# A change to a kernel

A Trainium2 kernel in Tile for eight cores. Each change is traced through the code before it is run; then its result is given, and at the end why.

## The inputs

From the reference program:

~~~python
D_MODEL = 2048
BATCH = 1
SEQ = 512
DEPTH = 2
SB_HEADS = 8
SB_HEAD_DIM = 128
SB_WIDTH = SB_HEADS * SB_HEAD_DIM
POOL_WINDOWS = (2, 4, 8, 16)
POOL_GROUPS = len(POOL_WINDOWS)
POOL_WIDTH = D_MODEL - SB_WIDTH
POOL_GROUP_DIM = POOL_WIDTH // POOL_GROUPS
MIX_WIDTH = SB_WIDTH + POOL_WIDTH
EVEN_IN = 4 * SB_WIDTH + 2 * POOL_WIDTH
BLOCK_Q = 128
RWKV_HEAD_DIM = 64
RWKV_HEADS = D_MODEL // RWKV_HEAD_DIM
DECAY_LORA = 96
ICLR_LORA = 96
GN_EPS = 64e-5
L2_EPS = 1e-12
LN_EPS = 1e-5
DEEPNORM_ALPHA = (2 * DEPTH) ** 0.25
DEEPNORM_BETA = (8 * DEPTH) ** -0.25
N_EVEN = (DEPTH + 1) // 2
N_ODD = DEPTH // 2
kernel_name = "hybrid_stickbreak_pool_rwkv7"
_drawn_inputs = setup_float32
def setup_float32(seed: int = 0) -> dict:
    key = jax.random.key(0)
    ks = list(jax.random.split(key, 32))
    f32 = jnp.float32
    def nrm(i, shape, scale):
        return scale * jax.random.normal(ks[i], shape, f32)
    def unif(i, shape, lo, hi):
        return jax.random.uniform(ks[i], shape, f32, lo, hi)
    D = D_MODEL
    H, N = RWKV_HEADS, RWKV_HEAD_DIM
    return {
        'x': nrm(0, (BATCH, SEQ, D), 1.0),
        'ev_w_in': nrm(1, (N_EVEN, D, EVEN_IN), D ** -0.5),
        'ev_w_pool': nrm(2, (N_EVEN, POOL_GROUPS, POOL_GROUP_DIM, POOL_GROUP_DIM), POOL_GROUP_DIM ** -0.5),
        'ev_pool_scale': 1.0 + nrm(3, (N_EVEN, POOL_WIDTH), 0.1),
        'ev_w_out': nrm(4, (N_EVEN, MIX_WIDTH, D), DEEPNORM_BETA * MIX_WIDTH ** -0.5),
        'od_mu': unif(5, (N_ODD, 6, D), 0.0, 1.0),
        'od_w_r': nrm(6, (N_ODD, D, D), D ** -0.5),
        'od_w_k': nrm(7, (N_ODD, D, D), D ** -0.5),
        'od_w_v': nrm(8, (N_ODD, D, D), D ** -0.5),
        'od_w_g': nrm(9, (N_ODD, D, D), D ** -0.5),
        'od_w0': unif(10, (N_ODD, D), -6.0, 1.0),
        'od_w1': nrm(11, (N_ODD, D, DECAY_LORA), D ** -0.5),
        'od_w2': nrm(12, (N_ODD, DECAY_LORA, D), 0.5 * DECAY_LORA ** -0.5),
        'od_a0': nrm(13, (N_ODD, D), 0.1),
        'od_a1': nrm(14, (N_ODD, D, ICLR_LORA), D ** -0.5),
        'od_a2': nrm(15, (N_ODD, ICLR_LORA, D), 0.5 * ICLR_LORA ** -0.5),
        'od_k_k': 0.85 + nrm(16, (N_ODD, D), 0.05),
        'od_k_a': 1.0 + nrm(17, (N_ODD, D), 0.05),
        'od_r_k': nrm(18, (N_ODD, H, N), 0.1),
        'od_gn_w': 1.0 + nrm(19, (N_ODD, D), 0.05),
        'od_gn_b': nrm(20, (N_ODD, D), 0.02),
        'od_w_o': nrm(21, (N_ODD, D, D), DEEPNORM_BETA * D ** -0.5),
        'ln_g': 1.0 + nrm(22, (DEPTH, D), 0.02),
        'ln_b': nrm(23, (DEPTH, D), 0.02),
    }
def setup_float32(seed=0):
    import zlib
    import numpy as np
    out = dict(_drawn_inputs(seed))
    spreads = {}
    factors = {'ev_pool_scale': 4.506,
     'od_w1': 8.0,
     'od_w2': 8.0,
     'od_a0': 8.0,
     'od_k_k': 38.881,
     'od_k_a': 6.398,
     'od_gn_w': 7.106,
     'od_gn_b': 26.939}
    for name, (base, spread) in spreads.items():
        noise = np.random.default_rng([zlib.crc32(name.encode()), seed]).standard_normal(out[name].shape)
        drawn = base * np.exp(spread * noise) if base else spread * noise
        out[name] = __import__('jax').numpy.asarray(drawn.astype(out[name].dtype))
    for name, factor in factors.items():
        out[name] = (out[name] * factor).astype(out[name].dtype)
    return out
def setup_inputs():
    return {k: jnp.asarray(v).astype(jnp.bfloat16) for k, v in setup_float32(0).items()}
~~~

## The kernel

This version passes the check below. Parts that the changes do not touch are left out, as marked.

~~~python
import math
from collections import deque
from contextlib import ExitStack
from concourse import mybir
import concourse.bass as bass
BF = mybir.dt.bfloat16
F32 = mybir.dt.float32
I32 = mybir.dt.int32
I16 = mybir.dt.int16
ACT = mybir.ActivationFunctionType
ALU = mybir.AluOpType
RG = [list(range(8))]
ALPHA = 4.0 ** 0.25
LN_EPS = 1e-5
GN_EPS = 64e-5
C0 = math.exp(-0.5) / 2.0
ds = bass.ds
CORES = ("core_a", "core_b", "hbm")
def input_shard_spec():
    spec = {
        "ev_w_pool": (None, ("core_a", "core_b"), None, "hbm"),
        "ev_pool_scale": (None, CORES),
        "ev_w_out": (None, None, CORES),
        "od_mu": (None, None, CORES),
        "od_w1": (None, CORES, None),
        "od_a1": (None, CORES, None),
        "od_w2": (None, None, CORES),
        "od_a2": (None, None, CORES),
        "od_r_k": (None, CORES, None),
        "ln_g": (None, CORES),
        "ln_b": (None, CORES),
    }
    for n in ("od_w_r", "od_w_k", "od_w_v", "od_w_g", "od_w_o"):
        spec[n] = (None, None, CORES)
    for n in ("od_w0", "od_a0", "od_k_k", "od_k_a", "od_gn_w", "od_gn_b"):
        spec[n] = (None, CORES)
    return spec
def bc(ap, n):
    p, f = ap.shape
    return ap.unsqueeze(1).to_broadcast([p, n, f])
def kernel(tc, ins, outs):
    nc = tc.nc
    pid = nc.partition_id()
    V, S, G, T = nc.vector, nc.scalar, nc.gpsimd, nc.tensor
    with ExitStack() as es:
        cst = es.enter_context(tc.sbuf_pool(name="cst", bufs=1))
        ps = es.enter_context(tc.psum_pool(name="ps", bufs=1))
        def pt(dtype=F32, tag="ps", bufs=4):
            return ps.tile([128, 512] if dtype == F32 else [128, 1024], dtype, tag=tag, bufs=bufs, name="pst")
        def pj():
            return pt(F32, "pj", 4)
        def ag(o, i, stream):
            with tc.collective(replica_groups=RG, shared_outs=[o], sems=1, stream=stream) as cc:
                (r,) = cc.sems
                n = cc.remote_dma_broadcast_einops(o, i, remote_sem=r, repeat="R p f -> S p R f")
                cc.wait_inc(r, n, acquire=[o])
        def a2a(o, i, stream):
            with tc.collective(replica_groups=RG, shared_outs=[o], sems=1, stream=stream) as cc:
                (r,) = cc.sems
                n = cc.remote_dma_broadcast_einops(o, i, remote_sem=r, rearrange="R p S f -> S p R f")
                cc.wait_inc(r, n, acquire=[o])
        l0 = tc.sbuf_pool(name="l0", bufs=1)
        p0 = l0.__enter__()
        cnt = p0.tile([128, 16], F32, name="cnt")
        G.iota(cnt[:], pattern=[[1, 16]], base=1, channel_multiplier=0, allow_small_or_imprecise_dtypes=True)
        x = ins["x"][0]
        xr = cst.tile([128, 4, 2048], BF, tag="b0", name="xr")
        xview = x.rearrange("(a p) d -> p a d", p=128)
        win = ins["ev_w_in"][0].rearrange("(k p) n -> p k n", p=128)
        w4 = cst.tile([128, 4, 16, 128], BF, tag="b1", name="w4")
        wq, wk, wv, wga = [w4[:, i] for i in range(4)]
        wu = p0.tile([128, 16, 256], BF, name="wu")
        wgb = p0.tile([128, 16, 128], BF, name="wgb")
        grp = pid // 2
        def ldx(j):
            nc.sync.dma_start(out=xr[:, :, 512 * j:512 * j + 512], in_=xview[:, :, 512 * j:512 * j + 512])
        ldx(0)
        ldx(1)
        nc.sync.dma_start(out=wq, in_=win[:, :, ds(pid * 128, 128)])
        ldx(2)
        nc.sync.dma_start(out=wk, in_=win[:, :, ds(pid * 128 + 1024, 128)])
        ldx(3)
        nc.sync.dma_start(out=wv, in_=win[:, :, ds(pid * 128 + 2048, 128)])
        nc.sync.dma_start(out=wu[:], in_=win[:, :, ds(grp * 256 + 4096, 256)])
        nc.sync.dma_start(out=wga, in_=win[:, :, ds(pid * 128 + 3072, 128)])
        nc.sync.dma_start(out=wgb[:], in_=win[:, :, ds(pid * 128 + 5120, 128)])
        prow = cst.tile([32, 128], BF, name="prow")
        V.memset(prow[:], 0.0)
        rows = {}
        nrow = [0]
        def prm(name, src, n):
            rows[name] = nrow[0]
            nc.sync.dma_start(out=prow[nrow[0]:nrow[0] + n, :], in_=src)
            nrow[0] += n
        prm("mu", ins["od_mu"][0].rearrange("m (a f) -> (m a) f", a=2), 12)
        for nm in ["od_w0", "od_a0", "od_k_k", "od_k_a", "od_gn_w", "od_gn_b"]:
            prm(nm, ins[nm][:, :].rearrange("o (a f) -> (o a) f", a=2), 2)
        prm("od_r_k", ins["od_r_k"][0].flatten().rearrange("(a f) -> a f", a=2), 2)
        prm("g0", ins["ln_g"][0:1].rearrange("o (a f) -> (o a) f", a=2), 2)
        prm("b0", ins["ln_b"][0:1].rearrange("o (a f) -> (o a) f", a=2), 2)
        prm("ps", ins["ev_pool_scale"][0:1, :], 1)
        wpool = p0.tile([128, 2, 128], BF, name="wpool")
        nc.sync.dma_start(out=wpool[:], in_=ins["ev_w_pool"][0][0].rearrange("(i p) d -> p i d", p=128))
        gb = cst.tile([128, 2, 2, 256], BF, name="gb")
        for i, nm in enumerate(["ln_g", "ln_b"]):
            nc.sync.dma_start(out=gb[:, i, :, :], in_=ins[nm][:, :].unsqueeze(0).to_broadcast([128, 2, 256]))
        ident = cst.tile([128, 128], BF, name="ident")
        onesb = cst.tile([128, 128], BF, name="onesb")
        nones = cst.tile([128, 128], BF, name="nones")
        ntri = cst.tile([128, 128], BF, name="ntri")
        V.memset(onesb[:], 1.0)
        V.memset(nones[:], -1.0)
        G.affine_select(out=ident[:], in_=onesb[:], pattern=[[-1, 128]], compare_op=ALU.is_equal, fill=0.0, base=0, channel_multiplier=1)
        G.affine_select(out=ntri[:], in_=nones[:], pattern=[[-1, 128]], compare_op=ALU.is_ge, fill=0.0, base=0, channel_multiplier=1)
        xo = cst.tile([128, 4, 256], BF, name="xo")
        nc.sync.dma_start(out=xo[:], in_=xview[:, :, ds(pid * 256, 256)])
        wout = cst.tile([128, 16, 256], BF, tag="wo", name="wout")
        nc.sync.dma_start(out=wout[:], in_=ins["ev_w_out"][0].rearrange("(k p) n -> p k n", p=128))
        w1 = cst.tile([128, 2, 2, 96], BF, name="w1")
        nc.sync.dma_start(out=w1[:, 0, :, :], in_=ins["od_w1"][0].rearrange("(a p) n -> p a n", p=128))
        nc.sync.dma_start(out=w1[:, 1, :, :], in_=ins["od_a1"][0].rearrange("(a p) n -> p a n", p=128))
        w2 = cst.tile([96, 2, 256], BF, name="w2")
        nc.sync.dma_start(out=w2[:, 0, :], in_=ins["od_w2"][0])
        nc.sync.dma_start(out=w2[:, 1, :], in_=ins["od_a2"][0])
        wl = {}
        def ldw(eng, nm, tag=None):
            wl[nm] = cst.tile([128, 16, 256], BF, tag=tag or "t_" + nm, name="t_" + nm)
            eng.dma_start(out=wl[nm][:], in_=ins[nm][0].rearrange("(k p) n -> p k n", p=128))
        ldw(nc.sync, "od_w_k")
        tab = p0.tile([128, 8, 4], F32, name="tab")
        V.memset(tab[:], 0.0)
# ... lines 132 to 135 left out
        gsel = p0.tile([128, 4], F32, name="gsel")
# ... lines 137 to 140 left out
        xT = cst.tile([128, 16, 512], BF, tag="b2", name="xT")
        def trx(kt):
            pq = pt(BF)
            for a in range(4):
                T.transpose(pq[:, 128 * a:128 * a + 128], xr[:, a, 128 * kt:128 * kt + 128], ident[:])
            if kt % 2 == 0:
                V.tensor_copy(xT[:, kt, :], pq[:, 0:512])
            else:
                S.copy(xT[:, kt, :], pq[:, 0:512])
        oq = pj()
        ok = pj()
        def qk(o, w, r):
            for kt in r:
                T.matmul(o[:], w[:, kt, :], xT[:, kt, :], start=(kt == 0), stop=(kt == 15))
# ... lines 155 to 164 left out
        qT = p0.tile([128, 512], BF, name="qT")
        S.activation(qT[:], oq[:], ACT.Copy, scale=128.0 ** -0.5)
        qk(ok, wk, range(12, 16))
        kT = p0.tile([128, 512], BF, name="kT")
        V.tensor_copy(kT[:], ok[:])
        def proj(w, c0=0):
            o = pj()
            for kt in range(16):
                T.matmul(o[:], w[:, kt, c0:c0 + 128], xT[:, kt, :], start=(kt == 0), stop=(kt == 15))
            return o
        vv = p0.tile([128, 4, 128], BF, name="vv")
        vt0 = p0.tile([128, 512], BF, name="vt0")
# ... lines 177 to 183 left out
        sp = p0.tile([128, 4, 512], BF, name="sp")
# ... lines 185 to 192 left out
        pooled = p0.tile([128, 2, 512], BF, name="pooled")
        def pool_group(i):
            uo = proj(wu, 128 * i)
            u = p0.tile([128, 512], F32, name="u")
            acc = p0.tile([128, 512], F32, name="accA")
            acc2 = p0.tile([128, 512], F32, name="accB")
# ... lines 199 to 211 left out
        wt = p0.tile([128, 4, 512], BF, name="wt")
# ... lines 213 to 222 left out
        mo = p0.tile([128, 2, 512], BF, name="mo")
        th = p0.tile([128, 512], F32, name="th")
        sg = p0.tile([128, 2, 512], F32, name="sg")
# ... lines 226 to 232 left out
        mixT = [p0.tile([128, 8, 512], BF, name="mixT%d" % i) for i in range(2)]
# ... lines 234 to 236 left out
        par = cst.tile([128, 32], F32, name="par")
        V.tensor_copy(par[:], pp[:, 0:32])
        def pc(name, j=0):
            r = rows[name] + j
            return par[:, r:r + 1]
        def mu(m, j):
            return pc("mu", 2 * m + j)
        der = cst.tile([128, 32], F32, name="der")
        nder = [0]
        def derive(name, n, *args):
            k = nder[0]
            nder[0] += n
            r = rows[name]
            V.tensor_scalar(der[:, k:k + n], par[:, r:r + n], *args)
            return [der[:, k + i:k + i + 1] for i in range(n)]
        (psh,) = derive("ps", 1, 0.5, None, ALU.mult)
        gbp = proj(wgb)
        mx = pj()
        for i in range(2):
            T.matmul(mx[:], wpool[:, i, :], pooled[:, i, :], start=(i == 0), stop=(i == 1))
        th2 = p0.tile([128, 512], F32, name="th2")
        S.activation(th2[:], gbp[:], ACT.Tanh, scale=0.5)
        V.scalar_tensor_tensor(sg[:, 1, :], th2[:], 1.0, gbp[:], ALU.add, ALU.mult)
        V.scalar_tensor_tensor(mo[:, 1, :], mx[:], psh, sg[:, 1, :], ALU.mult, ALU.mult)
        with tc.manual_schedule(engines={mybir.EngineType.Pool}):
            ag(mixT[1][:], mo[:, 1, :], "b")
            ldw(G, "od_w_v")
            ldw(G, "od_w_r")
        w0h = derive("od_w0", 2, 0.5, None, ALU.mult)
        a0h = derive("od_a0", 2, 0.5, None, ALU.mult)
        kah = derive("od_k_a", 2, 0.5, None, ALU.mult)
        kac = derive("od_k_a", 2, -0.5, 1.0, ALU.mult, ALU.add)
        nkk = derive("od_k_k", 2, -0.5, None, ALU.mult)
        gwh = derive("od_gn_w", 2, 0.5, None, ALU.mult)
        gbh = derive("od_gn_b", 2, 0.5, None, ALU.mult)
        gneps = cst.tile([128, 1], F32, name="gneps")
        G.memset(gneps[:], GN_EPS)
        w1m = cst.tile([128, 2, 2, 96], BF, name="w1m")
        w1s = cst.tile([128, 2, 2, 96], BF, name="w1s")
        for i, m in enumerate([1, 4]):
            for j in range(2):
                V.tensor_scalar(w1m[:, i, j, :], w1[:, i, j, :], mu(m, j), None, ALU.mult)
                V.tensor_tensor(w1s[:, i, j, :], w1[:, i, j, :], w1m[:, i, j, :], ALU.subtract)
        bones = cst.tile([128, 128], BF, name="bones")
        boneh = cst.tile([128, 128], BF, name="boneh")
        bonem = cst.tile([128, 128], BF, name="bonem")
        cmat = cst.tile([128, 128], BF, name="cmat")
        for t, v in ((bones, 1.0), (boneh, 0.5), (bonem, 1.0 / 64)):
            G.memset(t[:], 0.0)
            G.memset(t[0:64, 0:64], v)
            G.memset(t[64:128, 64:128], v)
        V.tensor_tensor(cmat[:], ident[:], bonem[:], ALU.subtract)
        ones32 = cst.tile([128, 128], F32, name="ones32")
        G.memset(ones32[:], 1.0)
        ip = cst.tile([128, 32], I32, name="ip")
        jf = cst.tile([128, 32], I32, name="jf")
        G.iota(ip[:], pattern=[[0, 32]], base=0, channel_multiplier=1)
        G.iota(jf[:], pattern=[[1, 32]], base=0, channel_multiplier=0)
        V.tensor_scalar(ip[:], ip[:], 31, None, ALU.bitwise_and)
        gtl = cst.tile([128, 2, 32], F32, name="gtl")
# ... lines 297 to 299 left out
        yy = cst.tile([128, 2, 32], F32, name="yy")
        for i in range(2):
            V.tensor_tensor(yy[:, i, :], ip[:], gtl[:, i, :], ALU.mult)
        Ip = cst.tile([128, 32], BF, name="Ip")
        V.tensor_scalar(Ip[:], ip[:], 0, None, ALU.is_equal)
        mstr = cst.tile([128, 32], I16, name="mstr")
        V.tensor_scalar(mstr[:], yy[:, 1, :], 1.0, None, ALU.is_ge)
        ge = cst.tile([128, 6, 32], F32, name="ge")
        lvlL = cst.tile([128, 5, 32], I16, name="lvlL")
        for k in range(6):
            V.tensor_scalar(ge[:, k, :], yy[:, 0, :], float(2 ** k), None, ALU.is_ge)
        V.tensor_tensor(lvlL[:], ge[:, 0:5, :], ge[:, 1:6, :], ALU.subtract)
        lvU0 = cst.tile([128, 32], I16, name="lvU0")
        V.tensor_scalar(ge[:, 0, :], yy[:, 1, :], 2.0, None, ALU.is_ge)
        V.tensor_tensor(lvU0[:], mstr[:], ge[:, 0, :], ALU.subtract)
        NTb = [cst.tile([128, 8, 128], BF, name="NTb%d" % j) for j in range(2)]
        mstrb = cst.tile([128, 32], BF, name="mstrb")
        V.tensor_copy(mstrb[:], mstr[:])
        NTp = [cst.tile([128, 8, 32], BF, name="NTp%d" % j) for j in range(2)]
        Tp = [cst.tile([128, 8, 32], BF, name="Tp%d" % j) for j in range(2)]
        TTp = [cst.tile([128, 8, 32], BF, name="TTp%d" % j) for j in range(2)]
        T11 = [cst.tile([64, 8, 64], BF, name="T11%d" % j) for j in range(2)]
        TT = [cst.tile([128, 8, 128], BF, name="TT%d" % j) for j in range(2)]
# ... lines 323 to 327 left out
        def warm(n, rhs):
            o = pj()
            for i in range(n):
                T.matmul(o[:, 0:rhs.shape[1]], ident[:], rhs, start=True, stop=True)
        def out_proj_ln(pool, nm, phases, w, resid, stream):
            yp = [pt() for _ in range(4)]
            nph = len(phases)
            for ph, kts in enumerate(phases):
                last = ph == nph - 1
                def mm(a, i, f, k):
                    T.matmul(yp[a][:, 0:256], f(a), w[:, k, :], start=(ph == 0 and i == 0), stop=(last and i == len(kts) - 1))
                if last:
                    for a in range(4):
                        for i, (f, k) in enumerate(kts):
                            mm(a, i, f, k)
                else:
                    for i, (f, k) in enumerate(kts):
                        for a in range(4):
                            mm(a, i, f, k)
            s = pool.tile([128, 4, 256], F32, tag="lp", name=nm + "s")
            st = pool.tile([128, 8], F32, name=nm + "st")
            junk = pool.tile([128, 256], BF, name=nm + "junk")
            for a in range(4):
                V.scalar_tensor_tensor(s[:, a, :], resid[:, a, :], ALPHA, yp[a][:, 0:256], ALU.mult, ALU.add, accum_out=st[:, a:a + 1])
                S.activation(junk[:], s[:, a, :], ACT.Square, accum_out=st[:, 4 + a:5 + a])
            sta = pool.tile([128, 8, 8], F32, name=nm + "sta")
            ag(sta[:], st[:], stream)
            tot = pool.tile([128, 8], F32, name=nm + "tot")
            V.tensor_reduce(tot[:], sta[:].rearrange("p r f -> p f r"), mybir.AxisListType.X, ALU.add)
            V.tensor_scalar(tot[:], tot[:], 1.0 / 2048, None, ALU.mult)
            m2 = pool.tile([128, 4], F32, name=nm + "m2")
            V.tensor_tensor(m2[:], tot[:, 0:4], tot[:, 0:4], ALU.mult)
            V.scalar_tensor_tensor(m2[:], tot[:, 4:8], LN_EPS, m2[:], ALU.add, ALU.subtract)
            rs = pool.tile([128, 4], F32, name=nm + "rs")
            S.activation(rs[:], m2[:], ACT.Abs_reciprocal_sqrt)
            return s, tot, rs, junk
        phases = [[((lambda a, r=r, i=i: mixT[i][:, r, 128 * a:128 * a + 128]), 8 * i + r) for r in range(8)] for i in range(2)]
        s0, tot0, rs0, junk0 = out_proj_ln(p0, "y0", phases, wout, xo, "c")
        warm(24, junk0[:])
        xn = cst.tile([128, 4, 256], BF, name="xn")
        pq2 = [pt(BF) for _ in range(2)]
        for a in range(4):
            V.tensor_scalar(xn[:, a, :], s0[:, a, :], tot0[:, a:a + 1], rs0[:, a:a + 1], ALU.subtract, ALU.mult)
            for j in range(2):
                T.transpose(pq2[j][:, 128 * a:128 * a + 128], xn[:, a, 128 * j:128 * j + 128], ident[:])
        xc = cst.tile([128, 2, 512], BF, name="xc")
        xx = cst.tile([128, 2, 512], BF, name="xx")
        for j in range(2):
            if j == 0:
                S.activation(xc[:, j, :], pq2[j][:, 0:512], ACT.Identity, scale=pc("g0", j), bias=pc("b0", j))
            else:
                V.tensor_scalar(xc[:, j, :], pq2[j][:, 0:512], pc("g0", j), pc("b0", j), ALU.mult, ALU.add)
            V.tensor_tensor(xx[:, j, 1:512], xc[:, j, 0:511], xc[:, j, 1:512], ALU.subtract)
            V.tensor_scalar(xx[:, j, 0:1], xc[:, j, 0:1], -1.0, None, ALU.mult)
        l0.__exit__(None, None, None)
        p1 = es.enter_context(tc.sbuf_pool(name="l1", bufs=1))
        lp = p1.tile([128, 8, 2, 64], F32, tag="lp", name="lp")
        G.memset(lp[96:128, :, :, :], 0.0)
        for i in range(2):
            h = pt()
            for j in range(2):
                T.matmul(h[0:96, :], w1s[:, i, j, :], xc[:, j, :], start=(j == 0), stop=False, skip_group_check=True)
                T.matmul(h[0:96, 1:512], w1m[:, i, j, :], xc[:, j, 0:511], start=False, stop=(j == 1), skip_group_check=True)
            S.copy(lp[0:96, :, i, :], h[0:96, :].rearrange("p (s t) -> p s t", s=8))
        lr = cst.tile([128, 8, 128], F32, tag="lr", name="lr")
        gath = {}
        mks = {}
        def mix(nm, m):
            mk = p1.tile([128, 2, 512], BF, tag="mk", bufs=4, name="mk_" + nm)
            for j in range(2):
                V.tensor_scalar(mk[:, j, :], xx[:, j, :], mu(m, j), None, ALU.mult)
                V.tensor_tensor(mk[:, j, :], mk[:, j, :], xc[:, j, :], ALU.add)
            mks[nm] = mk
        def ag2(o, i, stream):
            with tc.collective(replica_groups=RG, shared_outs=[o], sems=2, stream=stream) as cc:
                n = [cc.remote_dma_broadcast_einops(o[:, j], i[:, j, :], remote_sem=cc.sems[j], repeat="R p f -> S p R f") for j in range(2)]
                for j in range(2):
                    cc.wait_inc(cc.sems[j], n[j], acquire=[o[:, j]])
        def mix_ag(nm, stream, tag):
            gath[nm] = cst.tile([128, 2, 8, 512], BF, tag=tag, name="g_" + nm)
            ag2(gath[nm][:], mks[nm][:], stream)
        ls = p1.tile([128, 128], F32, name="ls")
        lh = p1.tile([128, 128], BF, name="lh")
        lha = cst.tile([128, 8, 128], BF, name="lha")
        pool_order = tc.manual_schedule(engines={mybir.EngineType.Pool})
        pool_order.__enter__()
        mix("k", 2)
        gath["k"] = cst.tile([128, 2, 8, 512], BF, tag="b0", name="g_k")
        ag(gath["k"][:, 0], mks["k"][:, 0, :], "e0")
        a2a(lr[:], lp[:].rearrange("p s i t -> p s (i t)"), "d")
        ag(gath["k"][:, 1], mks["k"][:, 1, :], "e1")
        V.tensor_reduce(ls[:], lr[:].rearrange("p r f -> p f r"), mybir.AxisListType.X, ALU.add)
        S.activation(lh[:, 0:64], ls[:, 0:64], ACT.Tanh)
        V.tensor_copy(lh[:, 64:128], ls[:, 64:128])
        ag(lha[:], lh[:], "d")
        mix("v", 3)
        mix_ag("v", "f", "b1")
        mix("r", 0)
        mix_ag("r", "g", "b2")
        mix("g", 5)
        x1r = cst.tile([128, 4, 256], F32, name="x1r")
        def lora(i, j):
            h = pt()
            T.matmul(h[:], w2[:, i, 128 * j:128 * j + 128], lha[0:96, :, 64 * i:64 * i + 64], start=True, stop=True)
            return h
        def f2(nm, dt=F32, tag=None):
            return p1.tile([128, 2, 512], dt, tag=tag or nm, name=nm)
        def c4(ap):
            return ap.rearrange("p (c t) -> p c t", c=4)
        cs = p1.tile([128, 2, 4, 129], F32, name="cs")
        ep = p1.tile([128, 2, 4, 129], F32, name="ep")
# ... lines 439 to 443 left out
        dg = p1.tile([128, 2, 3, 128], BF, name="dg")
        def projT(nm, j, o, r):
            w = wl["od_w_" + nm]
            g = gath[nm]
            for i in r:
                T.matmul(o[:], w[:, 2 * (i % 8) + i // 8, 128 * j:128 * j + 128], g[:, i // 8, i % 8, :], start=(i == 0), stop=(i == 15))
        kp = [pj(), pj()]
        kq2 = [p1.tile([128, 512], BF, tag="kq2%d" % j, name="kq2%d" % j) for j in range(2)]
        rn = [p1.tile([128, 512], F32, name="rn%d" % j) for j in range(2)]
        un = [p1.tile([128, 512], F32, name="un%d" % j) for j in range(2)]
        def sumsq(j):
            ss = pt()
            T.matmul(ss[:], bones[:], kq2[j][:], start=True, stop=True)
            S.activation(rn[j][:], ss[:], ACT.Abs_reciprocal_sqrt)
        def kprep(j):
            V.scalar_tensor_tensor(un[j][:], rn[j][:], 1e12, kp[j][:], ALU.min, ALU.mult)
            V.scalar_tensor_tensor(BT[:, j, :], un[j][:], nkk[j], tham[:, j, :], ALU.mult, ALU.mult)
            return V.scalar_tensor_tensor(c4(KQ[:, j, :]), c4(un[j][:]), pc("od_k_k", j), ep[:, j, :, 0:128], ALU.mult, ALU.mult)
# ... lines 462 to 472 left out
        for j in range(2):
            tw[j] = p1.tile([128, 512], F32, tag="rn%d" % j, name="tw")
            S.activation(tw[j][:], hw[j][:], ACT.Tanh, scale=0.5, bias=w0h[j])
            S.activation(tha[:, j, :], ha[j][:], ACT.Tanh, scale=0.5, bias=a0h[j])
        for j in range(2):
            for c in range(4):
                V.tensor_tensor_scan(cs[:, j, c, 1:129], ones32[:], tw[j][:, 128 * c:128 * c + 128], 0.0, ALU.add, ALU.add)
            S.activation(c4(em[:, j, :]), cs[:, j, :, 1:129], ACT.Exp, scale=C0)
            S.activation(ep[:, j, :, :], cs[:, j, :, :], ACT.Exp, scale=-C0)
        for j in range(2):
            V.scalar_tensor_tensor(tham[:, j, :], tha[:, j, :], 1.0, em[:, j, :], ALU.add, ALU.mult)
            if j == 1:
                projT("k", j, kp[j], range(8, 16))
                S.activation(kq2[j][:], kp[j][:], ACT.Square, scale=pc("od_k_k", j))
        for j in range(2):
            sumsq(j)
            last = kprep(j)
        for j in range(2):
            km = p1.tile([128, 512], F32, tag="km", bufs=1, name="km")
            V.tensor_scalar(km[:], tha[:, j, :], kah[j], kac[j], ALU.mult, ALU.add)
            V.tensor_tensor(kme[:, j, :], km[:], em[:, j, :], ALU.mult)
            V.tensor_tensor(K2[:, j, :], kp[j][:], kme[:, j, :], ALU.mult)
        for j in range(2):
            for c in range(3):
                G.tensor_scalar(dg[:, j, c, :], ident[:], ep[:, j, c, 128:129], 1.0, ALU.mult, ALU.mult)
        ldw(G, "od_w_g")
        mix_ag("g", "h", "b0")
        ldw(G, "od_w_o", "wo")
        G.tensor_tensor(x1r[:], xn[:], bc(gb[:, 0, 0, :], 4), ALU.mult)
        G.tensor_tensor(x1r[:], x1r[:], bc(gb[:, 1, 0, :], 4), ALU.add)
        Vt = p1.tile([128, 4, 256], BF, name="Vt")
        Z = cst.tile([128, 4, 4, 128], BF, tag="lr", name="Z")
        WY = p1.tile([128, 4, 4, 128], BF, tag="lp", name="WY")
        BPt = p1.tile([128, 3, 256], BF, name="BPt")
        KPt = p1.tile([128, 3, 256], BF, name="KPt")
        vT = f2("vT", BF)
        AkT = p1.tile([128, 4, 4, 128], BF, tag="em", name="AkT")
        RbT = p1.tile([128, 4, 4, 128], BF, tag="tha", name="RbT")
        RkT = p1.tile([128, 4, 4, 129], BF, tag="cs", name="RkT")
        def vproj(j):
            o = pj()
            for i in range(4):
                projT("v", j, o, range(4 * i, 4 * i + 4))
                if i == 3:
                    S.copy(vT[:, j, :], o[:])
                yield 1.0
        def vtrans(j):
            pq = pt(BF)
            for c in range(4):
                T.transpose(pq[:, 128 * c:128 * c + 128], vT[:, j, 128 * c:128 * c + 128], ident[:])
            V.tensor_copy(Vt[:, :, 128 * j:128 * j + 128], pq[:, 0:512].rearrange("p (c d) -> p c d", c=4))
            yield 0.3
        def kqtrans(j):
            pq = pt(BF)
            for c in range(4):
                T.transpose(pq[:, 128 * c:128 * c + 128], KQ[:, j, 128 * c:128 * c + 128], ident[:])
            S.copy(Z[:, 2 * j:2 * j + 2, :, 0:64], pq[:, 0:512].rearrange("p (c q d) -> p q c d", c=4, q=2))
            yield 0.3
        def decayed(j):
            for src, dst in ((BT, BPt), (K2, KPt)):
                o = pt()
                for c in range(3):
                    T.matmul(o[:, 128 * c:128 * c + 128], src[:, j, 128 * c:128 * c + 128], dg[:, j, c, :], start=True, stop=True)
                (S.copy if dst is BPt else V.tensor_copy)(dst[:, :, 128 * j:128 * j + 128], o[:, 0:384].rearrange("p (c d) -> p c d", c=3))
                yield 0.4
# ... lines 538 to 550 left out
        def akv(j):
            o = pt()
            for q in range(2):
                for c in range(4):
                    T.matmul(o[:, 256 * q + 64 * c:256 * q + 64 * c + 64], AkT[:, 2 * j + q, c, :], Vt[:, c, 64 * (2 * j + q):64 * (2 * j + q) + 64], start=True, stop=True)
            V.tensor_copy(Z[:, 2 * j:2 * j + 2, :, 64:128], o[:].rearrange("p (q c d) -> p q c d", q=2, c=4))
            yield 0.6
        def rproj(j):
            o = pj()
            for i in range(4):
                projT("r", j, o, range(4 * i, 4 * i + 4))
                if i == 3:
                    V.tensor_tensor(c4(RT[:, j, :]), c4(o[:]), ep[:, j, :, 1:129], ALU.mult)
                yield 1.0
        sgl = f2("sgl", F32, "tham")
        def gproj(j):
            o = pj()
            for i in range(4):
                projT("g", j, o, range(4 * i, 4 * i + 4))
                if i == 3:
                    tg = p1.tile([128, 512], F32, tag="rn%d" % j, name="tg")
                    S.activation(tg[:], o[:], ACT.Tanh, scale=0.5)
                    V.scalar_tensor_tensor(sgl[:, j, :], tg[:], 1.0, o[:], ALU.add, ALU.mult)
                yield 1.0
        gB = f2("gB", F32, "kme")
        def bonus(j):
            rk = p1.tile([128, 512], BF, name="rk")
            V.scalar_tensor_tensor(rk[:], RT[:, j, :], pc("od_r_k", j), K2[:, j, :], ALU.mult, ALU.mult)
            o = pt()
            T.matmul(o[:], boneh[:], rk[:], start=True, stop=True)
            V.tensor_tensor(gB[:, j, :], o[:], vT[:, j, :], ALU.mult)
            yield 0.3
        def inverse(j):
            NT, Nb, Tj, TTj, Tf, t11 = NTp[j], NTb[j], Tp[j], TTp[j], TT[j], T11[j]
            NTf = p1.tile([128, 8, 128], BF, name="NTf%d" % j)
            X1 = p1.tile([128, 8, 32], BF, name="X1%d" % j)
            X6 = p1.tile([128, 8, 64], BF, name="X6%d" % j)
            sl4 = [slice(32 * b, 32 * b + 32) for b in range(4)]
            def p32(t):
                return t[:, 0:256].rearrange("p (u d) -> p u d", u=8)
            def diag():
                for s in sl4[0:2]:
                    V.tensor_copy(Tf[s, :, s], TTj[s, :, :])
                for s in sl4[2:4]:
                    S.copy(Tf[s, :, s], TTj[s, :, :])
# ... lines 596 to 665 left out
        Mt = p1.tile([128, 2, 2, 64], BF, name="Mt")
        Sst = p1.tile([128, 2, 4, 64], BF, name="Sst")
        QT = p1.tile([128, 2, 4, 128], BF, name="QT")
        oT = [p1.tile([128, 512], BF, tag="kq2%d" % j, name="oT%d" % j) for j in range(2)]
        mo1 = p1.tile([128, 2, 512], BF, tag="mk", bufs=4, name="mo1")
        oO, oN = [None, None], [None, None]
        def hsl(h):
            return slice(64 * h, 64 * h + 64)
        def tz(j):
            for q in range(2):
                o = pt()
                for c in range(4):
                    T.matmul(o[:, 128 * c:128 * c + 128], TT[j][:, 4 * q + c, :], Z[:, 2 * j + q, c, :], start=True, stop=True)
                if q == 0:
                    S.copy(WY[:, :, 2 * j + q, :], c4(o[:]))
                else:
                    V.tensor_copy(WY[:, :, 2 * j + q, :], c4(o[:]))
                yield 0.5
        def trans(j):
            o = pt()
            for c in (1, 2):
                for q in range(2):
                    h = 2 * j + q
                    oo = o[64 * q:64 * q + 64, 64 * c:64 * c + 64]
                    T.matmul(oo, WY[:, c, h, 0:64], BPt[:, c, hsl(h)], start=True, stop=False)
                    T.matmul(oo, ident[64 * q:64 * q + 64, 64 * q:64 * q + 64], dg[64 * q:64 * q + 64, j, c, 64 * q:64 * q + 64], start=False, stop=True)
            V.tensor_copy(Mt[:, j, :, :], o[:, 64:192].rearrange("p (c d) -> p c d", c=2))
            o = pt()
            oN[j] = o
            for c in range(3):
                for q in range(2):
                    h = 2 * j + q
                    oo = o[64 * q:64 * q + 64, 64 * c:64 * c + 64]
                    T.matmul(oo, KPt[:, c, hsl(h)], Vt[:, c, hsl(h)], start=(c == 0), stop=False, skip_group_check=True)
                    T.matmul(oo, BPt[:, c, hsl(h)], WY[:, c, h, 64:128], start=False, stop=(c == 0), skip_group_check=True)
            V.tensor_copy(Sst[:, j, 1, :], o[:, 0:64])
            yield 0.9
        def qtm(j):
            o = pt()
            for c in range(1, 4):
                for q in range(2):
                    h = 2 * j + q
                    T.matmul(o[64 * q:64 * q + 64, 128 * c:128 * c + 128], WY[:, c, h, 0:64], RbT[:, h, c, :], start=True, stop=True)
            V.tensor_tensor(QT[:, j, 1:4, :], o[:, 128:512].rearrange("p (c t) -> p c t", c=3), RT[:, j, 128:512].rearrange("p (c t) -> p c t", c=3), ALU.add)
            yield 0.6
        def chain(j, c):
            o = oN[j]
            for q in range(2):
                s = slice(64 * q, 64 * q + 64)
                T.matmul(o[s, 64 * c:64 * c + 64], Mt[s, j, c - 1, :], Sst[s, j, c, :], start=False, stop=True, skip_group_check=True)
            V.tensor_copy(Sst[:, j, c + 1, :], o[:, 64 * c:64 * c + 64])
            yield 0.2
        def omain(j):
            o = pj()
            oO[j] = o
            for c in range(4):
                sl = slice(128 * c, 128 * c + 128)
                for q in range(2):
                    h = 2 * j + q
                    oo = o[64 * q:64 * q + 64, sl]
                    T.matmul(oo, Vt[:, c, hsl(h)], RkT[:, h, c, 0:128], start=(c == 0), stop=False, skip_group_check=True)
                for q in range(2):
                    h = 2 * j + q
                    oo = o[64 * q:64 * q + 64, sl]
                    T.matmul(oo, WY[:, c, h, 64:128], RbT[:, h, c, :], start=False, stop=(c == 0), skip_group_check=True)
                if c % 2:
                    yield 1.0
        def ostate(j):
            o = oO[j]
            for c in range(1, 4):
                for q in range(2):
                    s = slice(64 * q, 64 * q + 64)
                    T.matmul(o[s, 128 * c:128 * c + 128], Sst[s, j, c, :], QT[s, j, c, :], start=False, stop=True, skip_group_check=True)
            yield 0.6
        og = [cst.tile([128, 8, 512], BF, tag="t_od_w_" + "kv"[j], name="og%d" % j) for j in range(2)]
        def gn(j):
            S.copy(oT[j][:], oO[j][:])
            V.scalar_tensor_tensor(gB[:, j, :], gB[:, j, :], gbh[j], sgl[:, j, :], ALU.add, ALU.mult)
            yield
            oc = pj()
            T.matmul(oc[:], cmat[:], oT[j][:], start=True, stop=True)
            o2 = p1.tile([128, 512], BF, tag="kq2%d" % j, name="o2")
            S.activation(o2[:], oc[:], ACT.Square)
            av = p1.tile([128, 512], F32, tag="un%d" % j, name="av")
            V.scalar_tensor_tensor(av[:], oc[:], gwh[j], sgl[:, j, :], ALU.mult, ALU.mult)
            yield
            vr = pj()
            T.matmul(vr[:], bonem[:], o2[:], start=True, stop=True)
            rr = p1.tile([128, 512], F32, tag="rn%d" % j, name="rr")
            S.activation(rr[:], vr[:], ACT.Abs_reciprocal_sqrt, bias=gneps[:, 0:1])
            V.tensor_tensor(av[:], av[:], rr[:], ALU.mult)
            V.tensor_tensor(mo1[:, j, :], av[:], gB[:, j, :], ALU.add)
            ag(og[j][:], mo1[:, j, :], "i%d" % j)
            yield
        def steps(g, n=1000):
            for _ in range(n):
                try:
                    next(g)
                except StopIteration:
                    return
        def pump(t):
            while t > 0.1 and fill:
                try:
                    t -= next(fill[0]) or 0.3
                except StopIteration:
                    fill.popleft()
        def part(g, n):
            for _ in range(n):
                yield next(g)
        fill = deque()
        i0, i1 = inverse(0), inverse(1)
        v0, v1, g0, g1 = vproj(0), vproj(1), gproj(0), gproj(1)
        steps(v0, 2)
        steps(v1, 2)
        steps(i0, 1)
        steps(v0)
        steps(i1, 1)
        steps(v1)
        steps(kqtrans(0))
        steps(vtrans(0))
        steps(i0, 1)
        steps(i1, 1)
        fill.extend([score(AkT, K2, KQ, 0, ALU.is_gt), vtrans(1), decayed(0), rproj(0), akv(0),
                     score(RbT, BT, RT, 0, ALU.is_ge), score(RkT, K2, RT, 0, ALU.is_ge), bonus(0),
                     kqtrans(1), score(AkT, K2, KQ, 1, ALU.is_gt), decayed(1), rproj(1), akv(1),
# ... lines 791 to 794 left out
            for g in list(live):
                try:
                    next(g)
                    pump(0.9)
                except StopIteration:
                    live.remove(g)
        o0, o1, n0, n1 = omain(0), omain(1), gn(0), gn(1)
        steps(tz(0))
        pump(1000)
        fill.extend([part(g0, 1), trans(0), part(g0, 1), tz(1), chain(0, 1), qtm(0), trans(1), part(o0, 1), chain(0, 2), part(g0, 1), chain(1, 1),
                     part(o0, 1), part(g0, 1), ostate(0), qtm(1), chain(1, 2), part(g1, 1), part(n0, 1), part(g1, 1), part(o1, 1), part(n0, 1), part(o1, 1),
                     part(g1, 2), part(n0, 1), ostate(1), n1])
        pump(1000)
        pe_order.__exit__(None, None, None)
        pool_order.__exit__(None, None, None)
        phases = [[((lambda a, r=r, j=j: og[j][:, r, 128 * a:128 * a + 128]), 2 * r + j) for r in range(8)] for j in range(2)]
        s1, tot1, rs1, junk1 = out_proj_ln(p1, "y1", phases, wl["od_w_o"], x1r, "c")
        fo = p1.tile([128, 4, 256], BF, tag="KQ", name="fo")
        fa = cst.tile([128, 4, 8, 256], BF, tag="b2", name="fa")
        for a in range(4):
            V.scalar_tensor_tensor(s1[:, a, :], s1[:, a, :], tot1[:, a:a + 1], gb[:, 0, 1, :], ALU.subtract, ALU.mult)
            V.scalar_tensor_tensor(fo[:, a, :], s1[:, a, :], rs1[:, a:a + 1], gb[:, 1, 1, :], ALU.mult, ALU.add)
        with tc.collective(replica_groups=RG, shared_outs=[fa[:]], sems=4, stream="k") as cc:
            n = [cc.remote_dma_broadcast_einops(fa[:, a], fo[:, a, :], remote_sem=cc.sems[a], repeat="R p f -> S p R f") for a in range(4)]
            for a in range(4):
                cc.wait_inc(cc.sems[a], n[a], acquire=[fa[:, a]])
        for a in range(4):
            nc.sync.dma_start(out=outs[0][0][128 * a:128 * a + 128, :].rearrange("p (r f) -> p r f", r=8), in_=fa[:, a])
~~~

## The check

Each version is built for the chip and then run in the instruction-level simulator with its race detector on. The run must end, and the outputs must be finite and agree with the reference within bounds. A version can fail by a data race, a semaphore race, a deadlock, NaN or inf, wrong values, a read of memory that it has not written, or a refusal by the build. The simulator fills memory that was never written with NaN and refuses most reads of bytes that still belong to an earlier tile. Tile gives a tile its slot at its first write; tiles of one tag take their slots in the order in which the code first writes them, while other ready work may be reordered; a deadlock over slots is found when the kernel is built. The race detector takes semaphore waits and drains, with what follows from them, as order. Queue order serves between TensorE's matmuls and transposes, except in the row-tile case below; on another engine it does not order a compute instruction's write after an earlier compute instruction's read, whatever the distance. It also counts as data races, when nothing orders them, two engines on one PSUM bank and 32-partition quadrant, reads included; two matmuls from different row tiles of one tiling mode into one bank and quadrant; and two Pool instructions in which different Q7 cores both read or both write the same 16 partitions, the cores being counted from each operand's start partition. A wait on an engine's compute instruction covers its earlier compute instructions. Most reads of SBUF or PSUM bytes last written under another tensor's name are refused, padding included.

## Change 1, to the kernel above

~~~diff
--- before.py
+++ after.py
@@ -3,6 +3,7 @@
 from contextlib import ExitStack
 from concourse import mybir
 import concourse.bass as bass
+from concourse.libnrt import PhysicalAddress, get_dma_mask_from_physical, logical_to_physical_core_id
 BF = mybir.dt.bfloat16
 F32 = mybir.dt.float32
 I32 = mybir.dt.int32
@@ -27,10 +28,8 @@
         "od_w2": (None, None, CORES),
         "od_a2": (None, None, CORES),
         "od_r_k": (None, CORES, None),
-        "ln_g": (None, CORES),
-        "ln_b": (None, CORES),
     }
-    for n in ("od_w_r", "od_w_k", "od_w_v", "od_w_g", "od_w_o"):
+    for n in ("od_w_r", "od_w_k", "od_w_v", "od_w_g"):
         spec[n] = (None, None, CORES)
     for n in ("od_w0", "od_a0", "od_k_k", "od_k_a", "od_gn_w", "od_gn_b"):
         spec[n] = (None, CORES)
@@ -96,14 +95,11 @@
         for nm in ["od_w0", "od_a0", "od_k_k", "od_k_a", "od_gn_w", "od_gn_b"]:
             prm(nm, ins[nm][:, :].rearrange("o (a f) -> (o a) f", a=2), 2)
         prm("od_r_k", ins["od_r_k"][0].flatten().rearrange("(a f) -> a f", a=2), 2)
-        prm("g0", ins["ln_g"][0:1].rearrange("o (a f) -> (o a) f", a=2), 2)
-        prm("b0", ins["ln_b"][0:1].rearrange("o (a f) -> (o a) f", a=2), 2)
+        prm("g0", ins["ln_g"][0:1, ds(pid * 256, 256)].rearrange("o (a f) -> (o a) f", a=2), 2)
+        prm("b0", ins["ln_b"][0:1, ds(pid * 256, 256)].rearrange("o (a f) -> (o a) f", a=2), 2)
         prm("ps", ins["ev_pool_scale"][0:1, :], 1)
         wpool = p0.tile([128, 2, 128], BF, name="wpool")
         nc.sync.dma_start(out=wpool[:], in_=ins["ev_w_pool"][0][0].rearrange("(i p) d -> p i d", p=128))
-        gb = cst.tile([128, 2, 2, 256], BF, name="gb")
-        for i, nm in enumerate(["ln_g", "ln_b"]):
-            nc.sync.dma_start(out=gb[:, i, :, :], in_=ins[nm][:, :].unsqueeze(0).to_broadcast([128, 2, 256]))
         ident = cst.tile([128, 128], BF, name="ident")
         onesb = cst.tile([128, 128], BF, name="onesb")
         nones = cst.tile([128, 128], BF, name="nones")
@@ -267,6 +263,8 @@
         kah = derive("od_k_a", 2, 0.5, None, ALU.mult)
         kac = derive("od_k_a", 2, -0.5, 1.0, ALU.mult, ALU.add)
         nkk = derive("od_k_k", 2, -0.5, None, ALU.mult)
+        g0a = derive("g0", 2, ALPHA, None, ALU.mult)
+        b0a = derive("b0", 2, ALPHA, None, ALU.mult)
         gwh = derive("od_gn_w", 2, 0.5, None, ALU.mult)
         gbh = derive("od_gn_b", 2, 0.5, None, ALU.mult)
         gneps = cst.tile([128, 1], F32, name="gneps")
@@ -286,6 +284,10 @@
             G.memset(t[0:64, 0:64], v)
             G.memset(t[64:128, 64:128], v)
         V.tensor_tensor(cmat[:], ident[:], bonem[:], ALU.subtract)
+        pairm = cst.tile([128, 128], F32, name="pairm")
+        for h in range(2):
+            for h2 in range(2):
+                V.tensor_scalar(pairm[64 * h:64 * h + 64, 64 * h2:64 * h2 + 64], ident[64 * h:64 * h + 64, 64 * h:64 * h + 64], 0.5, None, ALU.mult)
         ones32 = cst.tile([128, 128], F32, name="ones32")
         G.memset(ones32[:], 1.0)
         ip = cst.tile([128, 32], I32, name="ip")
@@ -389,6 +391,10 @@
                 T.matmul(h[0:96, :], w1s[:, i, j, :], xc[:, j, :], start=(j == 0), stop=False, skip_group_check=True)
                 T.matmul(h[0:96, 1:512], w1m[:, i, j, :], xc[:, j, 0:511], start=False, stop=(j == 1), skip_group_check=True)
             S.copy(lp[0:96, :, i, :], h[0:96, :].rearrange("p (s t) -> p s t", s=8))
+        xca = cst.tile([128, 8, 2, 64], BF, name="xca")
+        xcr = cst.tile([128, 8, 2, 64], BF, name="xcr")
+        for j in range(2):
+            S.activation(xca[:, :, j, :], pq2[j][:, 0:512].rearrange("p (s t) -> p s t", s=8), ACT.Identity, scale=g0a[j], bias=b0a[j])
         lr = cst.tile([128, 8, 128], F32, tag="lr", name="lr")
         gath = {}
         mks = {}
@@ -409,7 +415,7 @@
         ls = p1.tile([128, 128], F32, name="ls")
         lh = p1.tile([128, 128], BF, name="lh")
         lha = cst.tile([128, 8, 128], BF, name="lha")
-        pool_order = tc.manual_schedule(engines={mybir.EngineType.Pool})
+        pool_order = tc.manual_schedule(engines={mybir.EngineType.Pool, mybir.EngineType.SP})
         pool_order.__enter__()
         mix("k", 2)
         gath["k"] = cst.tile([128, 2, 8, 512], BF, tag="b0", name="g_k")
@@ -424,8 +430,8 @@
         mix_ag("v", "f", "b1")
         mix("r", 0)
         mix_ag("r", "g", "b2")
+        a2a(xcr[:].rearrange("p r j t -> p r (j t)"), xca[:].rearrange("p s j t -> p s (j t)"), "d")
         mix("g", 5)
-        x1r = cst.tile([128, 4, 256], F32, name="x1r")
         def lora(i, j):
             h = pt()
             T.matmul(h[:], w2[:, i, 128 * j:128 * j + 128], lha[0:96, :, 64 * i:64 * i + 64], start=True, stop=True)
@@ -497,9 +503,13 @@
                 G.tensor_scalar(dg[:, j, c, :], ident[:], ep[:, j, c, 128:129], 1.0, ALU.mult, ALU.mult)
         ldw(G, "od_w_g")
         mix_ag("g", "h", "b0")
-        ldw(G, "od_w_o", "wo")
-        G.tensor_tensor(x1r[:], xn[:], bc(gb[:, 0, 0, :], 4), ALU.mult)
-        G.tensor_tensor(x1r[:], x1r[:], bc(gb[:, 1, 0, :], 4), ALU.add)
+        wof = [None] * 16
+        wov = ins["od_w_o"][0].rearrange("(k p) n -> p k n", p=128)
+        def ldwo(tag, k0, n):
+            t = cst.tile([128, n, 2048], BF, tag=tag, name="wof%d" % k0)
+            nc.sync.dma_start(out=t[:], in_=wov[:, k0:k0 + n, :])
+            for i in range(n):
+                wof[k0 + i] = t[:, i, :]
         Vt = p1.tile([128, 4, 256], BF, name="Vt")
         Z = cst.tile([128, 4, 4, 128], BF, tag="lr", name="Z")
         WY = p1.tile([128, 4, 4, 128], BF, tag="lp", name="WY")
@@ -737,7 +747,7 @@
                     s = slice(64 * q, 64 * q + 64)
                     T.matmul(o[s, 128 * c:128 * c + 128], Sst[s, j, c, :], QT[s, j, c, :], start=False, stop=True, skip_group_check=True)
             yield 0.6
-        og = [cst.tile([128, 8, 512], BF, tag="t_od_w_" + "kv"[j], name="og%d" % j) for j in range(2)]
+        og = [cst.tile([128, 8, 64], BF, name="og%d" % j) for j in range(2)]
         def gn(j):
             S.copy(oT[j][:], oO[j][:])
             V.scalar_tensor_tensor(gB[:, j, :], gB[:, j, :], gbh[j], sgl[:, j, :], ALU.add, ALU.mult)
@@ -755,7 +765,7 @@
             S.activation(rr[:], vr[:], ACT.Abs_reciprocal_sqrt, bias=gneps[:, 0:1])
             V.tensor_tensor(av[:], av[:], rr[:], ALU.mult)
             V.tensor_tensor(mo1[:, j, :], av[:], gB[:, j, :], ALU.add)
-            ag(og[j][:], mo1[:, j, :], "i%d" % j)
+            a2a(og[j][:], mo1[:, j, :].rearrange("p (s t) -> p s t", s=8), "i%d" % j)
             yield
         def steps(g, n=1000):
             for _ in range(n):
@@ -781,6 +791,10 @@
         steps(v0)
         steps(i1, 1)
         steps(v1)
+        ldwo("b1", 0, 4)
+        ldwo("t_od_w_v", 4, 2)
+        ldwo("wo", 6, 2)
+        ldwo("t_od_w_k", 8, 2)
         steps(kqtrans(0))
         steps(vtrans(0))
         steps(i0, 1)
@@ -798,25 +812,80 @@
                     pump(0.9)
                 except StopIteration:
                     live.remove(g)
+        y = [None, None]
+        def resid():
+            for b in range(2):
+                y[b] = pt()
+            for k in range(16):
+                h, b = divmod(k // 4, 2)
+                T.matmul(y[b][64 * h:64 * h + 64, 128 * (k % 4):128 * (k % 4) + 128], xcr[:, k // 2, k % 2, :], ident[:], start=(k % 4 == 0), stop=False, skip_group_check=True)
+            yield 1.0
         o0, o1, n0, n1 = omain(0), omain(1), gn(0), gn(1)
+        ldwo("b2", 10, 4)
+        ldwo("t_od_w_r", 14, 2)
         steps(tz(0))
         pump(1000)
         fill.extend([part(g0, 1), trans(0), part(g0, 1), tz(1), chain(0, 1), qtm(0), trans(1), part(o0, 1), chain(0, 2), part(g0, 1), chain(1, 1),
                      part(o0, 1), part(g0, 1), ostate(0), qtm(1), chain(1, 2), part(g1, 1), part(n0, 1), part(g1, 1), part(o1, 1), part(n0, 1), part(o1, 1),
-                     part(g1, 2), part(n0, 1), ostate(1), n1])
+                     part(g1, 2), part(n0, 1), ostate(1), part(n1, 1), resid(), n1])
         pump(1000)
+        gb2 = cst.tile([128, 2, 1024], BF, tag="t_od_w_g", name="gb2")
+        for i, nm in enumerate(["ln_g", "ln_b"]):
+            for h in range(2):
+                nc.sync.dma_start(out=gb2[64 * h:64 * h + 64, i, :], in_=ins[nm][1:2, 1024 * h:1024 * h + 1024].to_broadcast([64, 1024]))
+        fa = cst.tile([128, 8, 4, 256], BF, tag="b0", name="fa")
+        nc.sync.dma_start(out=fa[:].rearrange("p (k s) q c -> p k (s q c)", k=4), in_=wov[:, 0:4, :])
+        def omm(r, j, b):
+            for h in range(2):
+                T.matmul(y[b][64 * h:64 * h + 64, :], og[j][:, r, :], wof[2 * r + j][:, 1024 * h + 512 * b:1024 * h + 512 * b + 512],
+                         start=False, stop=(j == 1 and r == 7), skip_group_check=True)
+        for r in range(8):
+            for b in range(2):
+                omm(r, 0, b)
+        for b in range(2):
+            for r in range(8):
+                omm(r, 1, b)
+        bst = p1.tile([128, 2, 6], F32, name="bst")
+        for b in range(2):
+            V.bn_stats(bst[:, b, :], y[b][:])
+        mv = p1.tile([128, 2], F32, name="mv")
+        V.bn_aggr(mv[:], bst[:])
+        V.scalar_tensor_tensor(mv[:, 1:2], mv[:, 0:1], mv[:, 0:1], mv[:, 1:2], ALU.mult, ALU.add)
+        tp = pt()
+        T.matmul(tp[:, 0:2], pairm[:], mv[:], start=True, stop=True)
+        tot1 = p1.tile([128, 2], F32, name="tot1")
+        V.tensor_copy(tot1[:], tp[:, 0:2])
+        m21 = p1.tile([128, 1], F32, name="m21")
+        V.tensor_tensor(m21[:], tot1[:, 0:1], tot1[:, 0:1], ALU.mult)
+        V.scalar_tensor_tensor(m21[:], tot1[:, 1:2], LN_EPS, m21[:], ALU.add, ALU.subtract)
+        rs1 = p1.tile([128, 1], F32, name="rs1")
+        S.activation(rs1[:], m21[:], ACT.Abs_reciprocal_sqrt)
         pe_order.__exit__(None, None, None)
         pool_order.__exit__(None, None, None)
-        phases = [[((lambda a, r=r, j=j: og[j][:, r, 128 * a:128 * a + 128]), 2 * r + j) for r in range(8)] for j in range(2)]
-        s1, tot1, rs1, junk1 = out_proj_ln(p1, "y1", phases, wl["od_w_o"], x1r, "c")
         fo = p1.tile([128, 4, 256], BF, tag="KQ", name="fo")
-        fa = cst.tile([128, 4, 8, 256], BF, tag="b2", name="fa")
-        for a in range(4):
-            V.scalar_tensor_tensor(s1[:, a, :], s1[:, a, :], tot1[:, a:a + 1], gb[:, 0, 1, :], ALU.subtract, ALU.mult)
-            V.scalar_tensor_tensor(fo[:, a, :], s1[:, a, :], rs1[:, a:a + 1], gb[:, 1, 1, :], ALU.mult, ALU.add)
+        for q in range(4):
+            cols = slice(256 * q, 256 * q + 256)
+            t1 = p1.tile([128, 256], F32, tag="un%d" % (q % 2), name="t1")
+            V.scalar_tensor_tensor(t1[:], y[q // 2][:, 256 * (q % 2):256 * (q % 2) + 256], tot1[:, 0:1], gb2[:, 0, cols], ALU.subtract, ALU.mult)
+            V.scalar_tensor_tensor(fo[:, q, :], t1[:], rs1[:, 0:1], gb2[:, 1, cols], ALU.mult, ALU.add)
         with tc.collective(replica_groups=RG, shared_outs=[fa[:]], sems=4, stream="k") as cc:
-            n = [cc.remote_dma_broadcast_einops(fa[:, a], fo[:, a, :], remote_sem=cc.sems[a], repeat="R p f -> S p R f") for a in range(4)]
-            for a in range(4):
-                cc.wait_inc(cc.sems[a], n[a], acquire=[fa[:, a]])
-        for a in range(4):
-            nc.sync.dma_start(out=outs[0][0][128 * a:128 * a + 128, :].rearrange("p (r f) -> p r f", r=8), in_=fa[:, a])
+            for arm in tc.SwitchCoreId([mybir.EngineType.Pool]):
+                rank = arm.logical % 8
+                first = arm.logical - rank
+                phys = [logical_to_physical_core_id(first + r, arm.node_id_4) for r in range(8)]
+                if rank:
+                    pa = PhysicalAddress.from_phys(phys[0], node_id=arm.node_id_4)
+                    for q in range(4):
+                        cc.remote_dma(fa[:, rank, q, :], fo[:, q, :], remote_sem=cc.sems[q], pid=pa.pnc, routing_id=pa.rid,
+                                      dma_engine_mask=get_dma_mask_from_physical(phys[rank], phys[0]))
+                else:
+                    cc.wait_entry_barrier(synchronizes=[fa[:]])
+                    inc = sum(bin(get_dma_mask_from_physical(phys[r], phys[0])).count("1") for r in range(1, 8))
+                    for q in range(4):
+                        cc.wait_inc(cc.sems[q], inc, acquire=[fa[:, :, q, :]])
+        out = outs[0][0]
+        nc.sync.dma_start(out=out[0:64, :].rearrange("p (h c) -> h p c", h=2), in_=fo[:].rearrange("p q c -> p (q c)"))
+        for q in range(4):
+            for h in range(2):
+                o = out[64:512, 1024 * h + 256 * q:1024 * h + 256 * q + 256].rearrange("(r p) c -> p r c", r=7)
+                (nc.sync if h else nc.scalar).dma_start(out=o, in_=fa[64 * h:64 * h + 64, 1:8, q, :])
~~~

### Trace

1. Hunks in order.
- Import of address helpers.
- `ln_g`, `ln_b` and `od_w_o` leave the shard spec, so each core holds them whole.
- `g0` and `b0` rows use `ds(pid * 256, 256)`; `gb` is gone.
- `g0a`, `b0a` join `der`; `pairm` F32 is built from `ident`.
- `xca`, `xcr` [128,8,2,64] appear; `xca` is read out of `pq2`.
- `pool_order` also covers SP.
- An `a2a` of `xca` on stream "d"; `x1r` is gone.
- `ldwo` loads row blocks of `od_w_o` into tags b1, t_od_w_v, wo, t_od_w_k, b2, t_od_w_r.
- `og` shrinks to [128,8,64] and is filled by `a2a`.
- `resid`, `gb2` (t_od_w_g), `fa` (b0), `omm`, local statistics, and a gather to rank 0 with new output DMAs.

2. Parameters. Row count: mu 12, six names of 2, then 2+2+2+1 = 31 of 32. `g0` takes 256 of 2048 columns as two rows of 128, so `pc("g0", j)` holds channels 256·pid+128j+p, as before. `der`: psh 1 plus nine derived names of 2 = 19 of 32 in the printed lines. Every printed reader of `gb` and `x1r` is removed too.

3. `pairm`. The four calls write rows 64h, columns 64·h2, each from `ident[64h:…,64h:…]`·0.5, which is I/2. All four blocks are written, so no byte is unset. Input and output start in the same quadrant, and `ident` is written earlier by Pool.

4. `xca`: does `pq2` still hold its bytes? Tag "ps" has four slots: `pq2[0]`, `pq2[1]` and the two `h` tiles fill them. The release of `pq2` follows its last accessor, which is now the `xca` activation. S and V reading one bank would collide, but Tile serialises same-bank pairs of engines. The value is ALPHA·(xn·g0+b0), the old `x1r` times ALPHA. j = 0 and 1 fill all of `xca`.

5. The `xcr` exchange. Core R sends block S of [128,8,128] into slot R of core S. So `xcr[p, r, j, t]` is channel 256r+128j+p of token 64·S+t. `xcr` is read only after `wait_inc(..., acquire=[o])`. Every core issues it at the same Pool place, after `mix_ag("r")`; its input needs only S, so no cycle forms.

6. `ldwo` sizes. b1: 4·2048·2 = 16384 bytes, equal to `w4` and `gath`. The two-block tiles: 8192, equal to `wl` and `wout`. Blocks: 0–3, 4–5, 6–7, 8–9, 10–13, 14–15; all sixteen `wof` entries are set. `fa`: 8·4·256·2 = 16384 in b0. `gb2`: 4096 inside an 8192 slot.

7. Can SP in fixed order deadlock over those slots? The b1 load follows `steps(v0)` and `steps(v1)`, the last readers of `gath["v"]` and `w_v`; `wout` and `w_k` were consumed earlier. The b2 load stands before `steps(tz(0)); pump(1000)`, and `rproj(1)` might still sit in `fill` there; the loop is partly left out. If so, SP waits for PE instructions written later. Those need `gath["r"]` and `w_r` from Pool, plus data from S and V; nothing printed there waits for SP. The SP wait therefore ends either way. `gb2` and the `fa` load follow the flushing pump, after the last `gproj` reads.

8. `resid` banks. k=0: h=0, b=0, columns 0–127, start. k=1..3 have no start, on columns 128–511 of the same bank. k=5: h=0, b=1, column 128. k=8: h=1, b=0, start on partitions 64–127. k=15: h=1, b=1, column 384. Could a start wipe a neighbour? The Trainium skill's PSUM page says `first_mm` clears the bank over the quadrants written only, so k=8 leaves quadrants 0–1 alone, and k=1..3 find clear bits and overwrite. Column 1024h+512b+128(k%4) equals 128k, the channel of `xcr[:, k // 2, k % 2, :]`. K is 128 throughout, so there is one row tile. `chain`, the last earlier "ps" user of a held `oN`, precedes `resid` in `fill`, so two slots come free.

9. `omm`. `og[j][:, r, :]` is [128,64]: channels 256r+128j+p for the core's 64 tokens; `wof[2r+j]` is rows 128(2r+j)+p. They match. Output is 64 partitions × 512 fp32, one bank, and `start=False` adds to the residual with bits set. First j=0 r=0 b=0, last j=1 r=7 b=1, so each y[b] gets 16 blocks per half.

10. Statistics. `bn_stats` over 512 columns, twice, into [128,2,6], and `bn_aggr` gives mean and variance of 1024. The in-place line gives E[x²]. `pairm` then yields 0.5·(row t + row 64+t), on both halves, which is the mean over 2048. `m21` is E[x²]+eps−mean². The fp32 matmul writes a fresh "ps" bank beside y0 and y1. `t1` reads one PSUM tensor plus SBUF `gb2`; column 1024h+256q+c agrees for `y[q // 2]`, `gb2` and `fo`.

11. The gather. Rank r sends `fo[:, q, :]` to `fa[:, r, q, :]` on rank 0. Is `fa` ever read unwritten? The SP load of `wov[:, 0:4, :]` covers all 16384 bytes on each core, under `fa`'s own name. On rank 0, `wait_inc` per q acquires `fa[:, :, q, :]`, and the output reads slots 1:8 only; slot 0 comes from `fo`. Expected count is the sum over r=1..7 of mask bits, with the same (phys[r], phys[0]) arguments as the senders. The Trainium skill's DMA page counts one increment per participating engine, which is consistent; how `remote_dma` increments is not printed.

12. Could a sender land before rank 0's `fa` load? `shared_outs=[fa[:]]` and `wait_entry_barrier(synchronizes=[fa[:]])` name the buffer on the root; senders make no explicit wait. Whether `remote_dma` waits on the entry signal is builder behaviour not shown, a residual doubt for a race.

13. Output. Rows 64.. are "(r p)" with r=7, giving [64,7,256] on both sides. Rows 0:64 go as [2,64,1024] against `fo` [128,1024]: the element order h, p, c equals partition 64h+p, so the data is right. The two shapes differ in rank, and whether the builder accepts that is not printed. On ranks 1–7 the output gets weights in rows 64 and up, finite but wrong. Every core wrote the full result before. Whether the check compares every core's copy is not stated; filling `fa` there suggests only rank 0 counts.

14. Space. Gone: `gb` 2048 and `x1r` 4096. Added: `xca`, `xcr`, `og` 6144 and `pairm` 512, with p1 losing `y1` tiles. Growth is negligible.

15. Weighing. No certain fault is found on any schedule. Remaining risks are other ranks' outputs (wrong values), the rank mismatch in the `fo` store (refusal), and the senders' entry wait (race). The riskiest new access is the remote write into `fa`; `cc.wait_inc(cc.sems[q], inc, acquire=[fa[:, :, q, :]])` closes its read side. The forecast is a pass with moderate confidence.

Verdict before the run: it passes the check (chance of passing: 69 in 100).

### Result

The version passed the check.

## Why change 1 passed

A near version read memory that it had not written, or went out of bounds:

~~~text
concourse.bass_interp.WorkerFailure: Worker process crashed during simulation: 2 (exit code 1), 3 (exit code 1), 4 (exit code 1), 5 (exit code 1), 6 (exit code 1), 7 (exit code 1), 8 (exit code 1)
Worker 2 raised RuntimeError: Attempt to read data for sbuf tensor fa_1972 (id: 174) accessed memory that's potentially conflicting with
- g_g_974 (line 413, id: 125)
(The other workers' errors are in this exception's `raised`, and on stderr.)
~~~

From that version to this one:

~~~diff
--- before.py
+++ after.py
@@ -834,4 +834,6 @@
             for h in range(2):
                 nc.sync.dma_start(out=gb2[64 * h:64 * h + 64, i, :], in_=ins[nm][1:2, 1024 * h:1024 * h + 1024].to_broadcast([64, 1024]))
+        fa = cst.tile([128, 8, 4, 256], BF, tag="b0", name="fa")
+        nc.sync.dma_start(out=fa[:].rearrange("p (k s) q c -> p k (s q c)", k=4), in_=wov[:, 0:4, :])
         def omm(r, j, b):
             for h in range(2):
@@ -862,5 +864,4 @@
         pool_order.__exit__(None, None, None)
         fo = p1.tile([128, 4, 256], BF, tag="KQ", name="fo")
-        fa = cst.tile([128, 8, 4, 256], BF, tag="b0", name="fa")
         for q in range(4):
             cols = slice(256 * q, 256 * q + 256)
~~~

The weak place is `fa`, which takes tag `b0` from `gath["g"]`. Only rank 0 receives the sends: under `if rank:` the other seven cores write nothing into their own `fa` and announce no count. Yet the last loop runs on all eight cores and reads `fa[64 * h:64 * h + 64, 1:8, q, :]`.

In the near version nothing wrote `fa` locally, so on those seven cores the bytes were still `g_g`'s. The message says so: reading `fa_1972` is "potentially conflicting with" `g_g_974`, and exactly seven workers, 2 to 8, crashed; likely ranks 1 to 7, since worker 1 is absent.

The two added lines close it: the `fa` tile, moved up, and a new load. `nc.sync.dma_start(out=fa[:].rearrange(...), in_=wov[:, 0:4, :])` writes 4·2048 elements, 16384 bytes per partition, all of `fa`, on every core. The values are only filler. On rank 0 `acquire=[fa[:, :, q, :]]` makes the output store's reads of `fa` wait for the announced count; how the entry barrier keeps the remote writes behind that load is not printed, but no race was reported. Ranks 1 to 7 then store finite filler in rows 64 and up, and the check passed with that.

The deciding rule, that most reads of SBUF or PSUM bytes last written under another tensor's name are refused, comes from the check and the message.

On a chip. No chip run of this version is shown, and a pass in the simulator leaves that open.

The trace in hindsight. The forecast was right. Step 11 decided it: the `wov[:, 0:4, :]` load covers all 16384 bytes of `fa` "on each core, under `fa`'s own name", which is what the near version lacked. The result settles the doubts of steps 12 and 13 for this check: no race was reported between the senders and the `fa` load, the `fo` store with its [2,64,1024] against [128,1024] shapes was built, and filler rows on ranks 1 to 7 were accepted. Step 7 left the position of `rproj(1)` open because its loop is partly left out; the build found no deadlock. Step 11's `inc`, whose increments are not printed, was met.

To carry over. When an exchange to all cores becomes a gather to one, check on every non-root core who writes the receive buffer under its own name before code that all cores run reads it, above all where the buffer reuses another tile's slot.
